# A change to a kernel

A Trainium2 kernel in Tile. Each change is traced through the code before it is run; then its result is given, and at the end why.

## The inputs

From the reference program:

~~~python
D_MODEL = 1024
BATCH = 1
SEQ = 512
DEPTH = 1
SB_HEADS = 16
SB_HEAD_DIM = 64
SB_WIDTH = SB_HEADS * SB_HEAD_DIM
RET_HEADS = 4
RET_QK_DIM = 256
RET_V_DIM = 2 * RET_QK_DIM
RET_QK_WIDTH = RET_HEADS * RET_QK_DIM
RET_V_WIDTH = RET_HEADS * RET_V_DIM
N_BRANCH = 2
BLOCK = 128
D_FF = -(-8 * D_MODEL // (3 * 256)) * 256
ROPE_BASE = 10000.0
EPS = 1e-6
N_MOD = 6
IN_SPLITS = (SB_WIDTH, 2 * SB_WIDTH, 3 * SB_WIDTH,
             3 * SB_WIDTH + RET_QK_WIDTH,
             3 * SB_WIDTH + 2 * RET_QK_WIDTH,
             3 * SB_WIDTH + 2 * RET_QK_WIDTH + RET_V_WIDTH,
             3 * SB_WIDTH + 2 * RET_QK_WIDTH + 2 * RET_V_WIDTH)
IN_WIDTH = 3 * SB_WIDTH + 2 * RET_QK_WIDTH + 2 * RET_V_WIDTH + N_BRANCH * D_MODEL
CHUNK = 64
D_MIX = D_MODEL
A_HEADS = 8
A_HEAD_DIM = 64
A_WIDTH = A_HEADS * A_HEAD_DIM
IDX_HEADS = 8
IDX_DIM = 32
TOPK_MAX = 256
B_HEADS = 4
B_KEY_DIM = 64
B_VAL_DIM = 128
B_WIDTH = B_HEADS * B_VAL_DIM
B_KEY_WIDTH = B_HEADS * B_KEY_DIM
def setup_inputs(seed=0):
    out = dict(first_inputs(seed))
    for name, value in second_inputs(seed + 1).items():
        if name != "x":
            out[name + "_2"] = value
    return out
def setup_inputs(seed=0):
    import zlib
    import numpy as np
    out = dict(_drawn_inputs(seed))
    spreads = {}
    factors = {'g_norm1': 2.819,
     'b_branch': 8.0,
     'g_norm2': 2.822,
     'b_gate_2': 8.0,
     'gla_norm_2': 6.794,
     'rel_bias_2': 3.732,
     'norm_ffn_2': 3.945,
     'norm_final_2': 2.834}
    for name, (base, spread) in spreads.items():
        noise = np.random.default_rng([zlib.crc32(name.encode()), seed]).standard_normal(out[name].shape)
        drawn = base * np.exp(spread * noise) if base else spread * noise
        out[name] = jnp.asarray(drawn.astype(out[name].dtype))
    for name, factor in factors.items():
        out[name] = (out[name] * factor).astype(out[name].dtype)
    return out
~~~

## The kernel

This version passes the check below. Parts that the changes do not touch are left out, as marked.

~~~python
from collections import deque
from contextlib import ExitStack, nullcontext
import numpy as np
import concourse.bass as bass
import concourse.tile as tile
from concourse import mybir
F32 = mybir.dt.float32
F32R = mybir.dt.float32r
BF16 = mybir.dt.bfloat16
U8 = mybir.dt.uint8
AF = mybir.ActivationFunctionType
ALU = mybir.AluOpType
PSUM = bass.MemoryType.PSUM
DRAM = bass.MemoryType.DRAM
T = 512
D = 1024
KD = D // 128
FF = 2816
KF = FF // 128
# ... lines 20 to 22 left out
C_EYE, C_CHUNK, C_GLA = 3968, 4096, 4224
C_W = 4736
def constants():
    c = np.zeros((128, C_W), np.float32)
    p = np.arange(128)
    t = np.arange(T)
    inv = np.float32(10000.0) ** (-np.arange(0, 256, 2, dtype=np.float32) / np.float32(256))
    ang = inv[:, None] * t.astype(np.float32)[None, :]
    c[:, C_COS:C_COS + T] = np.cos(ang)
    c[:, C_SIN:C_SIN + T] = np.sin(ang)
    dist = t[None, :] - p[:, None]
    for h in range(4):
        lg = np.log(1.0 - 2.0 ** (-5.0 - h))
        c[:, C_DEC + h * T:C_DEC + (h + 1) * T] = np.where(dist >= 0, np.exp(np.maximum(dist, 0) * lg), 0.0) / 16.0
    c[:, C_RST:C_RST + T] = (t % 64 != 0)[None, :]
    i = np.arange(384)
    rel = np.where(i < 256, i - 128, i - 512)
    n = np.abs(rel)
    nf = np.maximum(n, 1).astype(np.float32)
    large = 8 + (np.log(nf / np.float32(8)) / np.float32(np.log(16.0)) * np.float32(8)).astype(np.int32)
    bucket = np.where(rel > 0, 16, 0) + np.where(n < 8, n, np.minimum(large, 15))
    c[0:32, C_ONEHOT:C_ONEHOT + 384] = bucket[None, :] == np.arange(32)[:, None]
    c[:, C_EYE:C_EYE + 128] = np.eye(128)
    c[:, C_CHUNK:C_CHUNK + 128] = np.where(p[None, :] // 64 <= p[:, None] // 64, 0.0, -NEG)
    blk = (p[:, None] // 64 == p[None, :] // 64) & (p[:, None] <= p[None, :])
    c[:, C_GLA:C_GLA + T] = np.tile(blk, (1, 4))
    return c
VECS = [("c", 8), ("b_ada", 48), ("g_norm1", 8), ("b_branch", 16), ("g_norm2", 8), ("g_final", 8),
        ("norm_mix_2", 8), ("gla_norm_2", 4), ("norm_ffn_2", 8), ("b_gate_2", 2)]
VOFF = {}
_o = 0
for _n, _k in VECS:
# ... lines 55 to 61 stand in the diff
G_FILL = 2.6
# ... lines 63 to 68 stand in the diff
        self.debt = 0.0
    def add(self, key, gen):
        self.q.append((key, gen))
    def step(self):
        key, gen = self.q[0]
        try:
            self.debt -= next(gen)
        except StopIteration:
            self.q.popleft()
    def fill(self, us):
        self.debt += us
        while self.debt > 0 and self.q:
            self.step()
        if not self.q:
            self.debt = 0.0
    def has(self, key):
        return any(k == key for k, _ in self.q)
    def need(self, key):
        while self.has(key):
            self.step()
        self.debt = max(self.debt, 0.0)
    def drain(self):
        while self.q:
            self.step()
        self.debt = 0.0
def run(gen):
    for _ in gen:
        pass
def build(tc, A, dump=None):
    nc = tc.nc
    with ExitStack() as es:
# ... lines 100 to 112 stand in the diff
            return x.bitcast(F32)
        def show(name, tiles):
            if dump is not None:
                dump(nc, name, tiles)
        def split(src, hi, lo):
            nc.scalar.copy(hi, src)
            nc.vector.tensor_sub(lo, src, f(hi))
        def split_new(src, tag):
            hi = new(tag, F32R)
            lo = new(tag, F32R)
            split(src, hi, lo)
            return hi, lo
        def mm3(ps, lh, ll, rh, rl, start, stop):
            nc.tensor.matmul(ps, lh, rh, start=start, stop=False)
            nc.tensor.matmul(ps, lh, rl, start=False, stop=False)
            nc.tensor.matmul(ps, ll, rh, start=False, stop=stop)
        low_engine = {"e": nc.vector}
        def weights(w, k0, kn, c0, ncol):
            raw = wtile("raw", [128, kn, ncol], F32)
            nc.sync.dma_start(raw, w[k0 * 128:(k0 + kn) * 128, c0:c0 + ncol].rearrange("(k p) n -> p k n", p=128))
            wh = wtile("wh", [128, kn, ncol], F32R)
            wl = wtile("wl", [128, kn, ncol], F32R)
            nc.scalar.copy(wh, raw)
            low_engine["e"].tensor_tensor(out=wl, in0=raw, in1=f(wh), op=ALU.subtract)
            return wh, wl
        def ksteps(kt, step):
            return [(b, min(step, kt - b)) for b in range(0, kt, step)]
        def gemm(w, kt, c0, X, evac, n0=0, k0w=0, tag="g"):
            ps = [psum(tag) for _ in range(2)]
            for b, kn in ksteps(kt, 4):
                wh, wl = weights(w, k0w + b, kn, c0, 256)
                for n, i in ((n, i) for i in range(kn) for n in range(2)) if kt == 4 else \
                        ((n, i) for n in range(2) for i in range(kn)):
                    s, k = slice(n * 128, n * 128 + 128), b + i
                    mm3(ps[n], wh[:, i, s], wl[:, i, s], X[k][0], X[k][1], b + i == 0, b + i == kt - 1)
                    if b + i == kt - 1:
                        evac(n0 + n, ps[n])
                    yield STEP
        def gemm_tok(w, c0, X, evac):
            ps = [psum("g") for _ in range(2)]
            for k0 in (0, 4):
                wh, wl = weights(w, k0, 4, c0, 256)
                for t in range(4):
                    o = ps[t // 2][:, (t % 2) * 256:(t % 2) * 256 + 256]
                    ts = slice(t * 128, t * 128 + 128)
                    for i in range(4):
                        k = k0 + i
                        xh, xl = X[k]
                        nc.tensor.matmul(o, xh[:, ts], wh[:, i], start=k == 0 and t % 2 == 0, stop=False)
                        nc.tensor.matmul(o, xh[:, ts], wl[:, i], start=False, stop=False)
                        nc.tensor.matmul(o, xl[:, ts], wh[:, i], start=False, stop=k == KD - 1 and t % 2 == 1)
                        if k == KD - 1 and t % 2 == 1:
                            for u in (t - 1, t):
                                evac(u, ps[u // 2][:, (u % 2) * 256:(u % 2) * 256 + 256])
                        yield STEP / 2
        HS = (slice(0, 256), slice(256, 512))
        def gemm_halves(w, kt, c0, ncol, X, evac, mid=None, n0=0):
            step = 1024 // ncol
            nt = ncol // 128
            ws = [weights(w, b, kn, c0, ncol) for b, kn in ksteps(kt, step)]
            for hf in range(2):
                ps = [psum("gz"[hf]) for _ in range(nt)]
                for j, (b, kn) in enumerate(ksteps(kt, step)):
                    wh, wl = ws[j]
                    for n in range(nt):
                        s = slice(n * 128, n * 128 + 128)
                        for i in range(kn):
                            k = b + i
                            mm3(ps[n][:, 0:256], wh[:, i, s], wl[:, i, s], X[k][0][:, HS[hf]], X[k][1][:, HS[hf]],
                                k == 0, k == kt - 1)
                        if k == kt - 1:
# ... lines 184 to 189 stand in the diff
            return t
        warm = small("warm", 1)
        nc.vector.memset(warm, 0.0)
        nc.scalar.activation(warm, warm, AF.Sigmoid)
        eye = const("eye", C_EYE, 128, eng=nc.scalar)
        vrows = [new("k")[:, 0:128] for _ in range(2)]
        for i, (n, k) in enumerate(VECS):
            o = VOFF[n] - (0 if i < 3 else 64)
            nc.scalar.dma_start(vrows[i > 2][o:o + k], A[n].rearrange("(k p) -> k p", p=128))
        ones = small("ones", 1)
        nc.vector.memset(ones, 1.0)
        half = small("half", 16)
        nc.vector.memset(half, -0.5)
        def rsqrt_cols(out, src, n, scale):
            t = small("ms", 16, bufs=2)
            nc.vector.tensor_scalar(t[:, :n], src, scale, EPS, op0=ALU.mult, op1=ALU.add)
            nc.gpsimd.tensor_tensor(out=out, in0=t[:, :n], in1=half[:, :n], op=ALU.pow)
        def spread(ps, col, c0=0, n=4):
            for t in range(n):
                nc.tensor.matmul(ps[:, t * 128:t * 128 + 128], col[:, c0 + t:c0 + t + 1].to_broadcast([128, 128]), eye,
                                 start=True, stop=True)
        def colsum(ps, c0, srcs, n=4):
            for t in range(n):
                for i, s in enumerate(srcs):
                    nc.tensor.matmul(ps[:, c0 + t:c0 + t + 1], s[:, t * 128:t * 128 + 128], ones[:, 0:1],
                                     start=i == 0, stop=i == len(srcs) - 1)
        w_ada4 = A["w_ada"].rearrange("(k p) (g n) -> p k g n", p=128, n=D)
        def ada_load(k, k0):
            tag = "raw" if k0 == 0 or k % 2 == 0 else "q" if k == 1 else "wl"
            n = 2 if tag == "q" else 4
            rows = []
            for j in range(k0, k0 + 4, n):
                raw = (new(tag) if n == 2 else wtile(tag, [128, 1024], F32)).rearrange("p (k n) -> p k n", n=256)
                for g in range(2):
                    nc.sync.dma_start(raw[:, :, g * 128:g * 128 + 128], w_ada4[:, j:j + n, g, k * 128:(k + 1) * 128])
                rows += [raw[:, i] for i in range(n)]
            return rows
        xr = []
        first = ada_load(0, 0)
        for t in range(4):
            xt = wtile("wh" if t < 3 else "wl", [128, D], F32)
            nc.sync.dma_start(xt, A["x"][t * 128:(t + 1) * 128])
            xr.append(xt)
        cols = small("cols", NVEC)
        def vec_cols(b):
            n = (64, NVEC - 64)[b]
            ps = psum("o")
            nc.tensor.transpose(ps[:, 0:n], vrows[b][0:n], eye[0:n, 0:n])
            nc.vector.tensor_copy(cols[:, 64 * b:64 * b + n], ps[:, 0:n])
        vec_cols(0)
        def col(n, i):
            return cols[:, VOFF[n] + i:VOFF[n] + i + 1]
        cact = small("cact", 8)
        nc.scalar.activation(cact, cols[:, 0:8], AF.Sigmoid)
        nc.vector.tensor_mul(cact, cact, cols[:, 0:8])
        bsc1 = small("bsc1", 8)
        nc.vector.tensor_scalar(bsc1, cols[:, VOFF["b_ada"] + 8:VOFF["b_ada"] + 16], 1.0, None, op0=ALU.add)
        w_in = A["w_in"]
        mod = small("mod", 48)
        def ada_part(raws, acc):
            for k in range(KD):
                w, c = raws[k], cact[:, k:k + 1]
                if k == 0:
                    nc.vector.tensor_scalar(acc, w, c, None, op0=ALU.mult)
                else:
                    nc.vector.scalar_tensor_tensor(out=acc, in0=w, scalar=c, in1=acc, op0=ALU.mult, op1=ALU.add)
        def ada_total(acc):
            ps = psum("o")
# ... lines 258 to 260 left out
        def arrive(k):
            raws = (first if k == 0 else ada_load(k, 0)) + ada_load(k, 4)
            wr = [new("q"), new("q")]
            nc.sync.dma_start(wr[0], w_in[k * 128:(k + 1) * 128, 0:512])
            last = nc.sync.dma_start(wr[1][:, 0:256], w_in[k * 128:(k + 1) * 128, 1024:1280])
# ... lines 266 to 281 left out
            junk = wtile("wl", [128, D], F32)
# ... lines 283 to 301 left out
        def ada_pair(c):
            raws = []
            for k0 in (0, 4):
                raw = wtile("raw", [128, 4, 256], F32)
# ... lines 306 to 318 left out
        def norm_mod(x, R, a, shift, out, sl=slice(0, T)):
            t = new("t")[:, sl]
            nc.vector.scalar_tensor_tensor(out=t, in0=x[:, sl], scalar=a, in1=R, op0=ALU.mult, op1=ALU.mult)
            hi, lo = out[0][:, sl], out[1][:, sl]
            if shift is None:
                split(t, hi, lo)
            else:
                nc.scalar.activation(hi, t, AF.Identity, bias=shift)
                nc.vector.scalar_tensor_tensor(out=lo, in0=t, scalar=shift, in1=f(hi), op0=ALU.add, op1=ALU.subtract)
        def pair(tag):
            return new(tag, F32R), new(tag, F32R)
# ... lines 330 to 345 left out
        ws = {}
        def w_split(k):
            wr = coming[k][1]
            wh = wtile("wh", [128, 1024], F32R)
            wl = wtile("wl", [128, 1024], F32R)
# ... lines 351 to 363 left out
        for k in range(KD):
# ... lines 365 to 370 left out
            wh, wl = ws[k]
# ... lines 372 to 381 left out
        def q_stack(ps, out, scale=1.0):
# ... lines 383 to 389 left out
        def k_stack(ps, out):
            for e in range(2):
                hr, lr = slice(64 * e, 64 * e + 64), slice(64 - 64 * e, 128 - 64 * e)
                t, lo = new("q", F32R), new("q", F32R)
# ... lines 394 to 408 left out
        def turn(blocks, rhs, out):
            for j in range(4):
                W = (4 - j) * 128
                tp = psum("r")
                for i in range(j, 4):
                    o, src = tp[:, (i - j) * 128:(i - j) * 128 + 128], blocks[i][:, j * 128:j * 128 + 128]
# ... lines 415 to 440 left out
        qs, ks, vs = [], [], {}
# ... lines 442 to 488 left out
        for h in range(17):
# ... lines 490 to 495 left out
            if h > 0:
                at = []
# ... lines 498 to 518 left out
        P2 = {}
        def rotary(d):
            hold = {}
# ... lines 522 to 536 left out
        def proj_ret(h, orr, last=None):
            for c in range(4):
                wh, wl = weights(A["w_proj_ret"], 4 * h, 4, 256 * c, 256)
# ... lines 540 to 559 left out
        for h in range(4):
# ... lines 561 to 572 left out
            def ev_g(n, ps):
                s = new("t")
                nc.scalar.activation(s, ps, AF.Sigmoid)
# ... lines 576 to 578 left out
            for c in range(2):
                run(gemm(w_in, KD, 7168 + 512 * h + 256 * c, H, ev_g, n0=2 * c))
                if c == 0:
                    ada_next()
                    for j in range(4):
                        W = (4 - j) * 128
                        js = slice(j * 128, j * 128 + 128)
                        z = psum("z")
                        for n in range(2):
                            mm3(z[:, 0:W], rk[n][0][:, js], rk[n][1][:, js], rq[n][0][:, j * 128:T], rq[n][1][:, j * 128:T],
# ... lines 589 to 591 left out
                        sh, sl = pair("q")
                        split(s[:, 0:W], sh[:, 0:W], sl[:, 0:W])
                        sc.append((sh, sl))
            of = []
            sq = None
            for e in range(4):
                o = psum("r")
                for j in range(4):
                    W = (4 - j) * 128
                    vh, vl = vv[e // 2][j // 2]
                    c0 = (j % 2) * 256 + (e % 2) * 128
                    mm3(o[:, j * 128:T], vh[:, c0:c0 + 128], vl[:, c0:c0 + 128], sc[j][0][:, 0:W], sc[j][1][:, 0:W],
                        j == 0, j == 3)
                oe = new("q")
                nc.scalar.copy(oe, o)
                of.append(oe)
                s = new("t")
                nc.scalar.activation(s, o, AF.Square)
                if sq is not None:
                    nc.gpsimd.tensor_tensor(out=s, in0=s, in1=sq, op=ALU.add)
                sq = s
            prev = []
            def ret_norm():
                yield
                st = psum("o")
                colsum(st, 0, [sq])
                rc = small("rc", 16, bufs=2)
                rsqrt_cols(rc[:, 0:4], st[:, 0:4], 4, 1.0 / 512)
                yield
                R = psum("o")
                spread(R, rc)
                for e in range(4):
                    nc.vector.tensor_mul(of[e], of[e], R)
                    nc.gpsimd.tensor_tensor(out=of[e], in0=of[e], in1=sg[e], op=ALU.mult)
                    prev.append(split_new(of[e], "q"))
            chain = ret_norm()
            if h < 3:
                rq, rk = {}, {}
                for i, _ in enumerate(gemm(w_in, KD, 3072 + 256 * (h + 1), H, rotary(rq))):
                    if i in (2, 6, 10):
                        next(chain, None)
                ada_next()
                run(gemm(w_in, KD, 4096 + 256 * (h + 1), H, rotary(rk)))
                proj_ret(h, prev)
        gret = {}
        for i, _ in enumerate(gates(10240, 8, "p", gret)):
            if i in (2, 6, 10):
                next(chain, None)
            if i % 16 == 15:
                ada_next()
        ada_finish()
        merged = {}
        def ev_merge(n, ps):
            m1 = new("q")
            nc.sync.dma_start(m1, m1spill[n])
# ... lines 647 to 656 stand in the diff
            def upd(n, ps, sl):
                if gate is None:
                    nc.vector.tensor_add(x[n][:, sl], ps, x[n][:, sl])
                else:
                    nc.vector.scalar_tensor_tensor(out=x[n][:, sl], in0=ps, scalar=mod[:, gate + n:gate + n + 1],
                                                   in1=x[n][:, sl], op0=ALU.mult, op1=ALU.add)
            def ev(n, ps):
                upd(n, ps, slice(0, T))
                for i, g in enumerate(nstat):
                    s = new("t")
                    nc.scalar.activation(s, x[n], AF.Square, scale=1.0 if g is None else col(g, n))
                    if part[i] is not None:
                        nc.gpsimd.tensor_tensor(out=s, in0=s, in1=part[i], op=ALU.add)
                    part[i] = s
            def ev_half(n, hf, ps):
                upd(n, ps, HS[hf])
                for i, g in enumerate(nstat):
                    s = new("t")[:, 0:256]
                    nc.scalar.activation(s, x[n][:, HS[hf]], AF.Square, scale=1.0 if g is None else col(g, n))
                    tails[hf][i].append(s)
            def mid(hf):
                st = psum("o")
                for i in range(len(nstat)):
                    colsum(st, 2 * i, [part[i][:, HS[hf]]] + tails[hf][i], 2)
                finish(hf, st)
            for c in range(3):
                run(gemm(w, kt, 256 * c, X, ev, n0=2 * c, tag="z" if kt == 4 and c == 1 else "g"))
            if kt <= 8:
                gemm_halves(w, kt, 768, 256, X, ev_half, mid, n0=6)
            else:
# ... lines 687 to 690 left out
                run(gemm1(w, kt, 768, X, ev6))
                gemm_halves(w, kt, 896, 128, X, ev_half, mid, n0=7)
        def gemm1(w, kt, c0, X, evac):
            ps = psum("g")
            for b, kn in ksteps(kt, 8):
                wh, wl = weights(w, b, kn, c0, 128)
                for i in range(kn):
                    mm3(ps, wh[:, i], wl[:, i], X[b + i][0], X[b + i][1], b + i == 0, b + i == kt - 1)
                yield STEP * kn
            evac(0, ps)
        def rstd(st, c0, out, oc):
            rsqrt_cols(out[:, oc:oc + 2], st[:, c0:c0 + 2], 2, 1.0 / D)
        x2 = []
        for k in range(KD):
            xk = new("p")
            nc.sync.dma_start(xk, xspill[k])
            x2.append(xk)
# ... lines 708 to 747 stand in the diff
        def fin3(hf, st):
            rc = small("rc", 16, bufs=2)
            m1 = small("rt", 2, bufs=2)
            nc.vector.tensor_scalar(m1, st[:, 0:2], 1.0 / D, EPS, op0=ALU.mult, op1=ALU.add)
            q = small("rq", 2, bufs=2)
            nc.vector.tensor_scalar(q, m1, EPS, None, op0=ALU.mult)
            nc.vector.scalar_tensor_tensor(out=q, in0=st[:, 2:4], scalar=1.0 / D, in1=q, op0=ALU.mult, op1=ALU.add)
            nc.gpsimd.tensor_tensor(out=rc[:, 2:4], in0=q, in1=half[:, 0:2], op=ALU.pow)
            nc.gpsimd.tensor_tensor(out=rc[:, 0:2], in0=m1, in1=half[:, 0:2], op=ALU.pow)
            R = psum("r")
            spread(R[:, 256:512], rc, 2, 2)
            for k in range(KD):
                norm_mod(x2[k], R[:, 256:512], gg[:, k:k + 1], None, H3[k], HS[hf])
            spread(R[:, 0:256], rc, 0, 2)
            nc.scalar.copy(R1[:, HS[hf]], R[:, 0:256])
        joint(A["w_ffn_out"], KF, hid, x2, 40, [None, "g_final"], fin3)
        show("y", x2)
        for k in range(KD):
            nc.gpsimd.dma_start(yspill[k], x2[k])
        w2 = A["w_in_2"]
        qi = [None] * 8
        def ev_qi(n, hf, ps):
            for e in range(4):
                h = 4 * n + e
                if qi[h] is None:
                    qi[h] = new("q", F32R)
                t, r = qi[h], slice(32 * e, 32 * e + 32)
                nc.scalar.copy(t[0:32, HS[hf]], ps[r])
                nc.scalar.copy(t[32:64, HS[hf]], ps[r])
                nc.vector.tensor_sub(t[64:96, HS[hf]], ps[r], f(t[0:32, HS[hf]]))
        gemm_halves(w2, KD, 1536, 256, H3, ev_qi)
        wps = psum("g")
        for k0 in (0, 4):
            raw = wtile("raw", [128, 4, 56], F32)
            nc.sync.dma_start(raw[:, :, 0:40], w2[k0 * 128:k0 * 128 + 512, 1792:1832]
                              .rearrange("(k p) n -> p k n", p=128))
            nc.sync.dma_start(raw[:, :, 40:56], w2[k0 * 128:k0 * 128 + 512, 2856:2872]
                              .rearrange("(k p) n -> p k n", p=128))
            wh = wtile("wh", [128, 4, 96], F32R)
            wl = wtile("wl", [128, 4, 96], F32R)
            nc.gpsimd.memset(f(wh), 0.0)
            nc.gpsimd.memset(f(wl), 0.0)
            split(raw[:, :, 0:40], wh[:, :, 0:40], wl[:, :, 0:40])
            split(raw[:, :, 40:56], wh[:, :, 64:80], wl[:, :, 64:80])
            for i in range(4):
                k = k0 + i
                mm3(wps[0:96], wh[:, i], wl[:, i], H3[k][0], H3[k][1], k == 0, k == 7)
        ki = new("q", F32R)
        nc.scalar.copy(ki[0:32], wps[0:32])
        nc.scalar.copy(ki[64:96], wps[0:32])
# ... lines 798 to 801 left out
        wt = psum("o")
        for i in range(3):
            nc.tensor.transpose(wt[:, i * 8:i * 8 + 8], wig[32:40, (i + 1) * 128:(i + 2) * 128], eye[32:40, 32:40])
        nc.vector.tensor_scalar(wi, wt[:, 0:24], 1.0 / 16.0, None, op0=ALU.mult)
        chunk = const("chunk", C_CHUNK, 128)
        masks = {0: chunk}
        def index_scores(i):
            W = (i + 1) * 128
            ts = slice(i * 128, W)
            scr = new("q")
            masks[i] = scr
            for h in range(8):
                z = psum("zr"[h % 2])
# ... lines 815 to 818 left out
                if h == 0:
                    nc.vector.tensor_scalar(scr[:, 0:W], d[:, 0:W], wc, None, op0=ALU.mult)
# ... lines 821 to 935 left out
        def gla_state(n, c):
# ... lines 937 to 946 left out
            for hh in range(2):
# ... lines 948 to 950 left out
                else:
                    src = st_n[(c - 1) // 4][:, ((c - 1) % 4) * 128:((c - 1) % 4) * 128 + 128]
                    nc.vector.scalar_tensor_tensor(out=dst[rr], in0=src[rr], scalar=gl["eb", n][rr, c:c + 1],
                                                   in1=kv[rr, hh * 128:hh * 128 + 128], op0=ALU.mult, op1=ALU.add)
        def gla_inner(h):
# ... lines 956 to 960 left out
            at = new("q")
# ... lines 962 to 964 left out
        def gla_out(h):
            n, rr = h // 2, slice(64 * (h % 2), 64 * (h % 2) + 64)
            at = gl["at", h]
# ... lines 968 to 982 left out
            st = psum("o")
# ... lines 984 to 988 left out
        def gla_norm(h):
            R = psum("o")
# ... lines 991 to 1050 left out
        for c in range(2):
            bg.add("va%d" % c, va_gemm(c))
            bg.add("qk%d" % c, gemm(w2, KD, 256 * c, H3, ev_qa))
            bg.add("qk%d" % c, gemm(w2, KD, 512 + 256 * c, H3, ev_ka))
        x3 = []
        def residual():
            for k in range(KD):
                xk = new("p")
                nc.sync.dma_start(xk, yspill[k])
                nc.vector.scalar_tensor_tensor(out=xk, in0=xk, scalar=col("g_final", k), in1=R1, op0=ALU.mult,
                                               op1=ALU.mult)
                x3.append(xk)
            def ev(n, ps):
                nc.vector.tensor_add(x3[n], ps, x3[n])
            late = [cat[4 + k] for k in range(4)]
            for c in range(4):
                yield from gemm(A["w_out_2"], 4, 256 * c, late, ev, n0=2 * c, k0w=4)
        bg.add("wo", residual())
        low_engine["e"] = nc.gpsimd
        gla = gla_steps()
        wait = next(gla)
        for i, us in enumerate(topk_steps()):
# ... lines 1073 to 1075 left out
            if wait is not None and not bg.has(wait):
                wait = next(gla, None)
        low_engine["e"] = nc.vector
        while wait is not None:
            bg.need(wait)
            bg.fill(G_FILL)
            wait = next(gla, None)
# ... lines 1083 to 1088 left out
        def dsa_weights(h, out, dgs):
            for i in range(4):
                W = (i + 1) * 128
                ts = slice(i * 128, W)
                mb = new("p")
                near = min(W, 256)
                nc.gpsimd.tensor_tensor(out=mb[:, W - near:W], in0=masks[i][:, W - near:W],
                                        in1=strips[h][:, 256 - near:256], op=ALU.add)
                if W > 256:
                    nc.gpsimd.tensor_scalar(mb[:, 0:W - 256], masks[i][:, 0:W - 256], far[:, h:h + 1], None, op0=ALU.add)
                z = psum("z")
                scores(z, W, ts, qa, ka, h)
                st = small("smx", 4, bufs=4)
                mn, sm, rs = (st[:, c:c + 1] for c in range(3))
                nc.vector.tensor_tensor_reduce(out=mb[:, 0:W], in0=z[:, 0:W], in1=mb[:, 0:W], op0=ALU.add, op1=ALU.min,
                                               scale=1.0, scalar=3e38, accum_out=mn)
                nc.scalar.activation(mb[:, 0:W], mb[:, 0:W], AF.Exp, bias=mn, scale=-1.0, accum_out=sm)
                nc.vector.reciprocal(rs, sm)
                nc.scalar.activation(dgs[:, ts], eye, AF.Copy, scale=rs)
                out.append(mb)
                yield
        prev = None
        for h in range(9):
            cur = None
            if h < 8:
                bg.need("qk%d" % (h // 4))
                cur = [], new("t")
                for _ in dsa_weights(h, *cur):
                    bg.fill(D_FILL[0])
            if h > 0:
                at = []
                for _ in turn(*prev, at):
                    bg.fill(D_FILL[1])
                bg.need("va%d" % ((h - 1) // 4))
                bg.fill(D_FILL[2])
                r = weigh(at, va[(h - 1) // 4], h - 1, "p")
                if r is not None:
# ... lines 1126 to 1143 stand in the diff
            nc.gpsimd.dma_start(nf[b], bass.AP(tensor=src.tensor, offset=src.offset + b * 512, ap=[[0, 128], [1, 512]]))
        y = [[None, None] for _ in range(4)]
        sfin = small("sfin", 8)
        for b in range(2):
            ps = [psum("g"), psum("g"), psum("g"), psum("o")] if b == 0 else \
                [psum("z"), psum("z"), psum("r"), psum("r")]
            for t in range(4):
                for k in range(4):
                    nc.tensor.matmul(ps[t][:, k * 128:k * 128 + 128], x3[4 * b + k][:, t * 128:t * 128 + 128], eye,
                                     start=k == 0, stop=False)
            held = []
            def products(t, k0, kn, wh, wl):
                ts = slice(t * 128, t * 128 + 128)
                for i in range(kn):
                    k = k0 + i
                    xh, xl = hid[k]
                    nc.tensor.matmul(ps[t], xh[:, ts], wh[:, i], start=False, stop=False)
                    nc.tensor.matmul(ps[t], xh[:, ts], wl[:, i], start=False, stop=False)
                    nc.tensor.matmul(ps[t], xl[:, ts], wh[:, i], start=False, stop=k == KF - 1)
            for k0, kn in ksteps(KF, 2):
                wh, wl = weights(A["w_ffn_down_2"], k0, kn, b * 512, 512)
                if k0 < KF - 6:
                    for t in range(4):
                        products(t, k0, kn, wh, wl)
                else:
                    held.append((k0, kn, wh, wl))
            for t in range(4):
# ... lines 1171 to 1175 left out
                if b == 0:
                    nc.vector.tensor_mul(y[t][0], ps[t], nf[0])
                    nc.vector.tensor_scalar(sfin[:, 2 * t:2 * t + 1], sfin[:, 2 * t:2 * t + 1], 1.0 / D, EPS, op0=ALU.mult,
                                            op1=ALU.add)
                else:
                    sm = small("fsum", 1, bufs=2)
                    nc.vector.tensor_scalar(sm, sfin[:, 2 * t + 1:2 * t + 2], 1.0 / D, sfin[:, 2 * t:2 * t + 1], op0=ALU.mult,
                                            op1=ALU.add)
                    rc = small("rfin", 1, bufs=2)
                    nc.gpsimd.tensor_tensor(out=rc, in0=sm, in1=half[:, 0:1], op=ALU.pow)
                    nc.scalar.activation(y[t][0], y[t][0], AF.Copy, scale=rc)
                    nc.vector.scalar_tensor_tensor(out=y[t][1], in0=ps[t], scalar=rc, in1=nf[1], op0=ALU.mult, op1=ALU.mult)
                    for c in range(2):
                        nc.sync.dma_start(A["out"][t * 128:(t + 1) * 128, c * 512:c * 512 + 512], y[t][c])
NAMES = ["x", "c", "w_ada", "b_ada", "g_norm1", "w_in", "b_branch", "w_proj_sb", "w_proj_ret", "w_out", "g_norm2",
         "w_ffn_in", "w_ffn_out", "g_final", "norm_mix_2", "w_in_2", "w_gate_up_2", "b_gate_2", "gla_norm_2",
         "w_out_2", "rel_bias_2", "norm_ffn_2", "w_ffn_gate_2", "w_ffn_up_2", "w_ffn_down_2", "norm_final_2"]
# ... lines 1193 to 1201 left out
def kernel(**inputs):
# ... lines 1203 to 1206 left out
    A = {n[3:]: nc.dram_tensor(n, a.shape, F32, kind="ExternalInput").ap() for n, a in arrays.items()}
    A["out"] = nc.dram_tensor("out", (T, D), F32, kind="ExternalOutput").ap()
    with tile.TileContext(nc) as tc:
        build(tc, A)
    r = run_bass_kernel_spmd(nc, [arrays], core_ids=[0])
    return r.results[0]["out"][None]
~~~

## The check

Each version is built for the chip and then run in the instruction-level simulator with its race detector on. The run must end, and the outputs must be finite and agree with the reference within bounds. A version can fail by a data race, a semaphore race, a deadlock, NaN or inf, wrong values, a read of memory that it has not written, or a refusal by the build. The simulator fills memory that was never written with NaN and refuses most reads of bytes that still belong to an earlier tile. Tile gives a tile its slot at its first write; tiles of one tag take their slots in the order in which the code first writes them, while other ready work may be reordered; a deadlock over slots is found when the kernel is built.

## Change 1, to the kernel above

~~~diff
--- before.py
+++ after.py
@@ -55,7 +55,9 @@
     VOFF[_n] = _o
     _o += _k
 NVEC = _o
-SLOTS = {"p": 32, "q": 36, "t": 12, "k": 3, "raw": 3, "wh": 3, "wl": 3}
+SLOTS = {"p": 32, "t": 12, "k": 3}
+MIX = {"q": 36, "raw": 3, "wh": 3, "wl": 3}
+FFN = {"S": 16, "raw": 5, "wh": 3, "wl": 3}
 STEP = 0.65
 SB_FILL = (1.14, 1.12, 0.46)
 T_FILL = (1.8, 2.35, 0.74)
@@ -63,6 +65,7 @@
 D_FILL = (1.2, 0.65, 0.84)
 X_EARLY = 4
 N_DIRECT = 2
+N_PLAIN = 2
 class Feed:
     def __init__(self):
         self.q = deque()
@@ -100,13 +103,23 @@
         P = es.enter_context(tc.tile_pool(name="sb", bufs=1))
         PS = es.enter_context(tc.tile_pool(name="ps", bufs=1, space=PSUM))
         DR = es.enter_context(tc.tile_pool(name="dr", bufs=1, space=DRAM))
+        region = {}
+        def lay_out(slots):
+            if region:
+                region.pop("es").close()
+            region["es"] = ExitStack()
+            region["pool"] = region["es"].enter_context(tc.tile_pool(name="rg", bufs=1, reuse_waits="tile"))
+            region["slots"] = slots
+        es.callback(lambda: region.pop("es").close())
         def new(tag, dt=F32):
-            return P.tile([128, T], dt, tag=tag, name=tag, bufs=SLOTS[tag])
+            if tag in SLOTS:
+                return P.tile([128, T], dt, tag=tag, name=tag, bufs=SLOTS[tag])
+            return region["pool"].tile([128, T], dt, tag=tag, name=tag, bufs=region["slots"][tag])
         def psum(tag):
             n = {"g": 3, "z": 2, "r": 2, "o": 1}[tag]
             return PS.tile([128, T], F32, tag=tag, name="ps_" + tag, bufs=n)
         def wtile(tag, shape, dt):
-            return P.tile(shape, dt, tag=tag, name=tag, bufs=SLOTS[tag])
+            return region["pool"].tile(shape, dt, tag=tag, name=tag, bufs=region["slots"][tag])
         def small(name, w, dt=F32, bufs=1):
             return P.tile([128, w], dt, tag=name, name=name, bufs=bufs)
         def f(x):
@@ -184,6 +197,23 @@
                             evac(n0 + n, hf, ps[n][:, 0:256])
                 if mid is not None:
                     mid(hf)
+        def gemm_quarters(w, c0, X, evac, n0=0):
+            ws = [weights(w, b, 4, c0, 256) for b in (0, 4)]
+            for hf in range(2):
+                ps = psum("gz"[hf])
+                for n in range(2):
+                    s = slice(n * 128, n * 128 + 128)
+                    for k in range(KD):
+                        wh, wl = ws[k // 4]
+                        xh, xl = X.at(k, hf)
+                        o = ps[:, n * 256:n * 256 + 256]
+                        st, sp = n == 0 and k == 0, n == 1 and k == KD - 1
+                        nc.tensor.matmul(o, wh[:, k % 4, s], xh, start=st, stop=False, skip_group_check=True)
+                        nc.tensor.matmul(o, wh[:, k % 4, s], xl, start=False, stop=False, skip_group_check=True)
+                        nc.tensor.matmul(o, wl[:, k % 4, s], xh, start=False, stop=sp, skip_group_check=True)
+                for n in range(2):
+                    evac(n0 + n, hf, ps[:, n * 256:n * 256 + 256])
+        lay_out(MIX)
         def const(name, off, w, rows=128, eng=None):
             t = new("k")[:, 0:w] if name is None else small(name, w)
             (eng or nc.gpsimd).dma_start(t[0:rows], A["consts"][0:rows, off:off + w])
@@ -647,10 +677,11 @@
             nc.vector.tensor_add(P2[n], ps, P2[n])
             nc.vector.tensor_mul(P2[n], P2[n], gret[n])
             nc.vector.tensor_add(P2[n], P2[n], m1)
-            merged[n] = split_new(P2[n], "q")
+            merged[n] = split_new(P2[n], "p")
         proj_ret(3, prev, ev_merge)
         ada_next()
         show("merged", [merged[n] for n in range(8)])
+        lay_out(FFN)
         def joint(w, kt, X, x, gate, nstat, finish):
             part = [None] * len(nstat)
             tails = [[[] for _ in nstat] for _ in range(2)]
@@ -708,40 +739,212 @@
         a2 = small("a2", 8)
         nc.vector.scalar_tensor_tensor(out=a2, in0=mod[:, 32:40], scalar=1.0,
                                        in1=cols[:, VOFF["g_norm2"]:VOFF["g_norm2"] + 8], op0=ALU.add, op1=ALU.mult)
-        H2 = [pair("p") for _ in range(KD)]
+        class Normed:
+            def __init__(self):
+                self.X = [new("p") for _ in range(KD)]
+                self.Q = {}
+                self.S = {}
+            def quarter(self, i, j):
+                if (i, j) not in self.Q:
+                    self.Q[i, j] = [wtile("S", [128, 4, 256], F32R) for _ in range(2)]
+                return self.Q[i, j]
+            def at(self, k, hf):
+                return [x[:, k % 4] for x in self.quarter(1 + hf, 1 + k // 4)]
+            def put(self, hf, a, shift, R):
+                for k in range(KD):
+                    x = self.X[k][:, HS[hf]]
+                    nc.vector.scalar_tensor_tensor(out=x, in0=a[2][k][:, HS[hf]], scalar=a[0](k), in1=R, op0=ALU.mult,
+                                                   op1=ALU.mult)
+                    hi, lo = self.at(k, hf)
+                    if shift is None:
+                        split(x, hi, lo)
+                    else:
+                        nc.scalar.activation(hi, x, AF.Identity, bias=shift(k))
+                        nc.vector.scalar_tensor_tensor(out=lo, in0=x, scalar=shift(k), in1=f(hi), op0=ALU.add,
+                                                       op1=ALU.subtract)
+                        nc.scalar.activation(x, x, AF.Identity, bias=shift(k))
+            def sums(self):
+                def of(i, j, k):
+                    return self.X[4 * (j - 1) + k][:, HS[i - 1]]
+                t = {n: [new("t") for _ in range(2)] for n in (6, 7)}
+                tt = {n: [x.rearrange("p (k n) -> p k n", n=256) for x in t[n]] for n in t}
+                for k in range(4):
+                    a, b, c, d = of(1, 1, k), of(1, 2, k), of(2, 1, k), of(2, 2, k)
+                    s2, s3 = tt[6][k // 2][:, k % 2], tt[7][k // 2][:, k % 2]
+                    nc.vector.tensor_sub(s3, a, c)
+                    nc.vector.tensor_add(c, c, d)
+                    nc.vector.tensor_sub(s2, c, a)
+                    nc.vector.tensor_sub(a, b, s2)
+                    yield
+                for n in (6, 7, 5, 3):
+                    self.S[n] = [wtile("S", [128, 4, 256], F32R) for _ in range(2)]
+                    hi, lo = self.S[n]
+                    if n in t:
+                        for h in range(2):
+                            split(tt[n][h], hi[:, 2 * h:2 * h + 2], lo[:, 2 * h:2 * h + 2])
+                    else:
+                        for k in range(4):
+                            split(of(2 if n == 5 else 1, 1, k), hi[:, k], lo[:, k])
+                    yield
+                self.S[1], self.S[2], self.S[4] = self.Q[1, 1], self.Q[1, 2], self.Q[2, 2]
+                del self.Q[2, 1]
+        class Block:
+            def __init__(self, rows, cols, X, out, tok=False):
+                self.rows, self.cols, self.X, self.out, self.tok = rows, cols, X, out, tok
+                self.kn = len(rows[0])
+                self.raw, self.w, self.ps, self.sb = {}, {}, {}, {}
+                self.done = set()
+            def load(self, i, j):
+                t = wtile("raw", [128, self.kn, 256], F32)
+                w, c = self.cols[j - 1]
+                ks, a = self.rows[i - 1], 0
+                while a < len(ks):
+                    b = a + 1
+                    while b < len(ks) and ks[b] == ks[b - 1] + 1:
+                        b += 1
+                    nc.sync.dma_start(t[:, a:b], w[ks[a] * 128:(ks[a] + b - a) * 128, c:c + 256]
+                                      .rearrange("(k p) n -> p k n", p=128))
+                    a = b
+                self.raw[i, j] = t
+            def sub(self, out, a, b):
+                nc.gpsimd.tensor_tensor(out=out, in0=a, in1=b, op=ALU.subtract)
+            def prep(self, i):
+                raw = self.raw
+                if i == 1:
+                    self.load(1, 1)
+                    src = raw[1, 1]
+                elif i == 2:
+                    self.load(2, 1)
+                    src = raw[2, 1]
+                elif i == 6:
+                    self.load(1, 2)
+                    self.load(2, 2)
+                    t1, t3, t4 = raw[1, 1], raw[1, 2], raw[2, 1]
+                    self.sub(t1, raw[1, 2], raw[1, 1])
+                    t2 = wtile("S", [128, self.kn, 256], F32)
+                    self.sub(t2, raw[2, 2], t1)
+                    self.sub(t3, raw[2, 2], raw[1, 2])
+                    self.sub(t4, raw[2, 1], t2)
+                    self.T = {6: t2, 7: t3, 5: t1, 3: raw[2, 2], 4: t4}
+                    src = t2
+                else:
+                    src = self.T[i]
+                wh = wtile("wh", [128, self.kn, 256], F32R)
+                wl = wtile("wl", [128, self.kn, 256], F32R)
+                split(src, wh, wl)
+                self.w[i] = wh, wl
+            BANK = {1: "A", 6: "A", 5: "A", 3: "A", 2: "B", 7: "C", 4: "C"}
+            TAG = {"A": "g", "B": "z", "C": "r"}
+            def product(self, i):
+                b = self.BANK[i]
+                first, last = i in (1, 2, 7), i in (3, 2, 4)
+                if first:
+                    self.ps[b] = psum(self.TAG[b])
+                ps = self.ps[b]
+                wh, wl = self.w.pop(i)
+                sh, sl = self.X.S[i]
+                for n in range(2):
+                    o = ps[:, n * 256:n * 256 + 256]
+                    s = slice(n * 128, n * 128 + 128)
+                    for k in range(self.kn):
+                        st = first and n == 0 and k == 0
+                        sp = last and n == 1 and k == self.kn - 1
+                        if self.tok:
+                            nc.tensor.matmul(o, sh[:, k, s], wh[:, k], start=st, stop=False, skip_group_check=True)
+                            nc.tensor.matmul(o, sh[:, k, s], wl[:, k], start=False, stop=False, skip_group_check=True)
+                            nc.tensor.matmul(o, sl[:, k, s], wh[:, k], start=False, stop=sp, skip_group_check=True)
+                        else:
+                            nc.tensor.matmul(o, wh[:, k, s], sh[:, k], start=st, stop=False, skip_group_check=True)
+                            nc.tensor.matmul(o, wh[:, k, s], sl[:, k], start=False, stop=False, skip_group_check=True)
+                            nc.tensor.matmul(o, wl[:, k, s], sh[:, k], start=False, stop=sp, skip_group_check=True)
+                self.done.add(i)
+                self.after(i)
+            def after(self, i):
+                if i in (1, 6, 5):
+                    self.sb[i] = new("t")
+                    nc.scalar.copy(self.sb[i], self.ps["A"])
+                if i == 2:
+                    nc.vector.tensor_add(self.sb[1], self.ps["B"], self.sb[1])
+                    self.out(1, 1, self.sb[1])
+                if i in (5, 7) and {5, 7} <= self.done:
+                    nc.vector.tensor_add(self.sb[5], self.ps["C"], self.sb[5])
+                    self.out(2, 2, self.sb[5])
+                if i == 3:
+                    self.out(1, 2, self.ps["A"])
+                if i == 4:
+                    nc.vector.tensor_add(self.sb[6], self.ps["C"], self.sb[6])
+                    self.out(2, 1, self.sb[6])
+        def play(steps):
+            for b, i in steps[:2]:
+                b.prep(i)
+            for n, (b, i) in enumerate(steps):
+                if n + 2 < len(steps):
+                    c, j = steps[n + 2]
+                    c.prep(j)
+                b.product(i)
+                yield b, i
+        def woven(blocks):
+            steps = []
+            for n, b in enumerate(blocks):
+                if n == 0:
+                    steps += [(b, 1), (b, 2)]
+                steps += [(b, 6), (b, 7), (b, 5)]
+                if n + 1 < len(blocks):
+                    c = blocks[n + 1]
+                    steps += [(c, 1), (b, 3), (b, 4), (c, 2)]
+                else:
+                    steps += [(b, 3), (b, 4)]
+            return steps
+        X2 = Normed()
         def fin2(hf, st):
             rc = small("rc", 16, bufs=2)
             rstd(st, 0, rc, 0)
             R = psum("r")
             spread(R, rc, 0, 2)
-            for k in range(KD):
-                norm_mod(x2[k], R[:, 0:256], a2[:, k:k + 1], mod[:, 24 + k:25 + k], H2[k], HS[hf])
+            X2.put(hf, (lambda k: a2[:, k:k + 1], None, x2), lambda k: mod[:, 24 + k:25 + k], R[:, 0:256])
         joint(A["w_out"], KD, merged, x2, 16, [None], fin2)
         show("x2", x2)
-        def ffn_hidden(w_a, ca, w_u, cu, X):
-            hid = []
-            for c in range(11):
-                act = {}
-                def ev_a(n, ps, sl=slice(0, T)):
-                    s = new("t")
-                    if n not in act:
-                        act[n] = new("t")
-                    nc.scalar.activation(s[:, sl], ps, AF.Sigmoid)
-                    nc.vector.tensor_mul(act[n][:, sl], ps, s[:, sl])
-                def ev_u(n, ps):
-                    nc.vector.tensor_mul(act[n], ps, act[n])
-                    i = len(hid)
-                    hid.append(split_new(act[n], "p" if i < 4 else "q"))
-                if c == 0:
-                    gemm_halves(w_a, KD, ca, 256, X, lambda n, hf, ps: ev_a(n, ps, HS[hf]))
-                else:
-                    run(gemm(w_a, KD, ca + 256 * c, X, ev_a))
-                run(gemm(w_u, KD, cu + 256 * c, X, ev_u))
-            return hid
-        hid = ffn_hidden(A["w_ffn_in"], 0, A["w_ffn_in"], FF, H2)
+        def ffn_hidden(wa, ca, wu, cu, X):
+            hid = [new("p") for _ in range(2 * N_PLAIN)]
+            sums = X.sums()
+            act = {}
+            def ev_a(n, hf, ps):
+                s = new("t")[:, 0:256]
+                if n not in act:
+                    act[n] = new("t")
+                nc.scalar.activation(s, ps, AF.Sigmoid)
+                nc.vector.tensor_mul(act[n][:, HS[hf]], ps, s)
+            def ev_u(n, hf, ps):
+                nc.vector.tensor_mul(hid[n][:, HS[hf]], ps, act[n][:, HS[hf]])
+            for c in range(N_PLAIN):
+                gemm_quarters(wa, ca + 256 * c, X, ev_a, n0=2 * c)
+                gemm_quarters(wu, cu + 256 * c, X, ev_u, n0=2 * c)
+                for _ in range(4):
+                    next(sums, None)
+            run(sums)
+            blocks = []
+            for s in range(N_PLAIN, 11):
+                hold = {}
+                hid += [new("p") for _ in range(2)]
+                def out(i, j, c, s=s, hold=hold):
+                    if j == 1:
+                        g = new("t")
+                        nc.scalar.activation(g, c, AF.Sigmoid)
+                        (nc.vector if i == 1 else nc.gpsimd).tensor_tensor(out=c, in0=c, in1=g, op=ALU.mult)
+                    hold[i, j] = c
+                    if (i, 1) in hold and (i, 2) in hold:
+                        for e in range(2):
+                            es = slice(e * 256, e * 256 + 256)
+                            nc.vector.tensor_mul(hid[2 * s + e][:, HS[i - 1]], hold[i, 2][:, es], hold[i, 1][:, es])
+                blocks.append(Block((range(0, 4), range(4, 8)), ((wa, ca + 256 * s), (wu, cu + 256 * s)), X, out))
+            for _ in play(woven(blocks)):
+                pass
+            lay_out(MIX)
+            return [split_new(h, "p" if i < 2 else "q") for i, h in enumerate(hid)]
         gg = small("gg", 8)
         nc.vector.tensor_mul(gg, cols[:, VOFF["g_final"]:VOFF["g_final"] + 8],
                              cols[:, VOFF["norm_mix_2"]:VOFF["norm_mix_2"] + 8])
+        hid = ffn_hidden(A["w_ffn_in"], 0, A["w_ffn_in"], FF, X2)
         H3 = [pair("p") for _ in range(KD)]
         yspill = DR.tile([KD, 128, T], F32, name="yspill")
         R1 = new("k")
@@ -1126,18 +1329,18 @@
                     cat[(h - 1) // 2] = r
             prev = cur
         bg.drain()
+        lay_out(FFN)
         show("cat", [cat[n] for n in range(8)])
-        H4 = [pair("p") for _ in range(KD)]
+        X4 = Normed()
         def fin4(hf, st):
             rc = small("rc", 16, bufs=2)
             rstd(st, 0, rc, 0)
             R = psum("r")
             spread(R, rc, 0, 2)
-            for k in range(KD):
-                norm_mod(x3[k], R[:, 0:256], col("norm_ffn_2", k), None, H4[k], HS[hf])
+            X4.put(hf, (lambda k: col("norm_ffn_2", k), None, x3), None, R[:, 0:256])
         joint(A["w_out_2"], 4, cat, x3, None, [None], fin4)
         show("x4", x3)
-        hid = ffn_hidden(A["w_ffn_gate_2"], 0, A["w_ffn_up_2"], 0, H4)
+        hid = ffn_hidden(A["w_ffn_gate_2"], 0, A["w_ffn_up_2"], 0, X4)
         nf = [new("k"), new("k")]
         src = A["norm_final_2"]
         for b in range(2):
~~~

### Trace

1. Hunks in order.
 a. `SLOTS` keeps p 32, t 12, k 3. `MIX` gets q 36, raw/wh/wl 3 each; `FFN` gets S 16, raw 5, wh 3, wl 3. `N_PLAIN = 2` is new.
 b. `lay_out` closes the region pool and opens another; `new` and `wtile` take region tags from it.
 c. `gemm_quarters` puts two 256-column outputs in one PSUM bank (g, then z). `lay_out(MIX)` runs at the start.
 d. `merged` goes to p instead of q, then `lay_out(FFN)`.
 e. `Normed`, `Block`, `play`, `woven`: seven-product scheme, tags S, raw, wh, wl, t, p and banks g, z, r. `ffn_hidden` is rewritten, ending with `lay_out(MIX)` and a split of 22 tiles.
 f. The tail makes `lay_out(FFN)`, `X4`, and the second `ffn_hidden` call.

2. Space of the two layouts. A q tile is 512*4 = 2048 B, a weight tile 4*256*4 = 4096 B. MIX: 36*2048 + 9*4096 = 73728 + 36864 = 110592 B. FFN: (16+5+3+3)*4096 = 110592 B. They are equal, and the old allocation held the same 110592 B beside p, t and k. Growth is nil.

3. Does `merged` fit in p? The names printed as p are the gates `gret` (8), and x2 (8) afterwards; P2 and H have their allocation in lines left out. After `joint` starts: merged 16, x2 8, `X2.X` 8 = 32 of 32. That fits exactly, and `merged` is released by the last half of `joint`. During the merge itself the count depends on unseen lines, so nothing is concluded there.

4. Does any region tile outlive its region? The q tiles before `lay_out(FFN)` are `m1` and `prev`, both consumed by `proj_ret(3, prev, ev_merge)`. S tiles are read only by work that the code issues before `lay_out(MIX)`. No later printed line reads an old region tile. How the builder orders the change of pools rests on `reuse_waits="tile"`.

5. `gemm_quarters` and `has_written`. For one bank, the only start is `n == 0 and k == 0`. For n=1, k=0 the columns 256..511 have clear bits, so the first product overwrites and the rest add. The Trainium skill's PSUM page names exactly this idiom: `first_mm` on the first matmul of the bank only, disjoint columns. Closed.

6. Algebra of the seven products. With a, b = token half 1 and c, d = token half 2: s3 = a-c, c becomes c+d (S1), s2 = S1-a, a becomes b-s2 (S4). Weights: t1 = B12-B11, t2 = B22-t1, t3 = B22-B12, t4 = B21-t2. Bank A gathers P1, P6, P5, P3, which is C12. Copy after 1 plus P2 is C11. Copy after 5 plus P7 is C22. Copy after 6 plus P7 plus S-product A22*(B21-t2) is C21, the sign being taken up by t4. `S[3]` comes from `of(1,1,k)` = S4 and `S[5]` from `of(2,1,k)` = S1. Values agree.

7. `woven` interleaves (c,1) between (b,5) and (b,3). Could the start flag of c clear b's bits? `self.ps[b] = psum(self.TAG[b])` is per block, and g has 3 bufs, so c's bank A is another bank. Bank C (r) of b is finished by 4 before c's 7. No clash.

8. S slots: four quarters are 8 tiles, `self.S[6], [7], [5], [3]` are 8 more: 16 of 16. `t2` needs a seventeenth. Quarter (2,1) has no product in the blocks; its last reads are in the plain gemms, so 2 slots free up, and each t2 dies at the split and the t4 subtraction. Raw: block b holds 4, `prep(c,1)` takes the fifth, `prep(c,2)` comes after prep(b,5) has read t1, so one is free. Both work out.

9. `subtract` on GpSimd works on SBUF tiles only, and `out` for i == 2 multiplies `sb` tiles, not PSUM. For (1,2) the PSUM tile is read by VectorE with one PSUM input. Legal.

10. p during the blocks: x2 8 + `X.X` 8 + hid 4 = 20, then the `X.X` tiles die at the end of `sums`, and hid grows to 22: 30 of 32.

11. Now the closing split: `return [split_new(h, "p" if i < 2 else "q") for i, h in enumerate(hid)]`. hid has 2*N_PLAIN = 4 entries plus 2 for each s in 2..10, i.e. 18, so 22 = KF. For i=0: hi, lo bring p to 32. h0 dies, leaving 31. For i=1: hi takes 32, and lo1 needs a slot while h1 must stay alive for it. Is this a deadlock? Splits with i >= 2 write q tiles, are ready independently, and release h2, a p slot. So p can get out if such work is taken ahead.

12. q for the same split. i = 2..21 is 20 entries, each with hi and lo: 40 tiles. `MIX = {"q": 36, ...}` after the fresh `lay_out(MIX)` gives 36. The removed code had `"p" if i < 4 else "q"`: 18 entries, 36 tiles, exactly the 36 slots. The new bound leaves 4 tiles too many.

13. Can four q tiles be released in time? Run it: i=2 takes q slots 1, 2; i=3 slots 3, 4; the middle, i=11, slots 19, 20; i=19 slots 35, 36. i=20 wants 37 and 38. The readers of `hid` are in `joint(A["w_ffn_out"], KF, hid, ...)`. Its c loop runs `gemm(w, kt, 256*c, X, ev, ...)` for three c, each over k = 0..21, and then `gemm1` and `gemm_halves` read all k again. So hi/lo of hid[2] has its last read in `gemm_halves(w, kt, 896, ...)`, half 1. That lies after the first gemm, whose k=20 product needs hid[20].

14. The cycle: hi of hid[20] waits for a q slot; a q slot waits for the last reader of an earlier hid tile; that reader is a matmul in the last half. Its accumulation and the update of `x2` follow k=20 products in the same PSUM group. `X[20][0]` in that group is the tile that has no slot. No reordering helps, since all 40 tiles must be live together. Slots cannot be borrowed from p, since the tag is fixed per tile.

15. The second call, with X4, repeats the same count: `products` reads `hid[k]` for b = 0 and b = 1, 40 q tiles against 36. It is reached only after the first.

16. Weighing. Step 12 to 14 is certain on every schedule and is found when slots are assigned, before any instruction runs. The p squeeze of step 11 is second and has a way out. The pool change of step 4 is only an open matter of the builder. The forecast is a slot deadlock found at build, in tag q, at the split of the first FFN's hidden tiles.

Verdict before the run: it deadlocks (chance of passing: 4 in 100).

### Result

The version deadlocked.

~~~text
DeadlockException: Deadlock detected!
Tile q_10896 (needed by I-10898, InstTensorCopy from kernel.py::131) is waiting for a slot of tag 'q' (without tag= or offset=, a tile's tag is its name) of pool 'rg' (bufs=36); all of that tag's slots are held by q_10824, q_10825, q_10828, q_10829, q_10832, q_10833, q_10836, q_10837, q_10840, q_10841, q_10844, q_10845, q_10848, q_10849, q_10852, q_10853, q_10856, q_10857, q_10860, q_10861, q_10864, q_10865, q_10868, q_10869, q_10872, q_10873, q_10876, q_10877, q_10880, q_10881, q_10884, q_10885, q_10888, q_10889, q_10892, q_10893.
Tile wh_11168 (needed by I-11170, InstTensorCopy from kernel.py::148) is waiting for a slot of tag 'wh' (without tag= or offset=, a tile's tag is its name) of pool 'rg' (bufs=3); all of that tag's slots are held by wh_11076, wh_11108, wh_11138.
Tile ps_g_11105 (needed by I-11124, InstMatmult from kernel.py::139) is waiting for a slot of tag 'g' of pool 'ps' (bufs=3); all of that tag's slots are held by ps_g_10922, ps_g_10923, ps_g_11104.
Tile raw_11256 (needed by I-11257, InstDMACopy from kernel.py::145) is waiting for a slot of tag 'raw' (without tag= or offset=, a tile's tag is its name) of pool 'rg' (bufs=3); all of that tag's slots are held by raw_11166, raw_11196, raw_11226.
If the tiles on a line above must be live at the same time, raise bufs= for their tag or give some of them another tag.
  line 1412, in kernel: with tile.TileContext(nc) as tc:
~~~

## Trying a fix

Steps 12 to 14 found it: `q_10896` is the hi half of `hid[20]`, refused by tag q of pool `rg` (bufs=36), whose 36 holders are the splits of `hid[2]` to `hid[19]`. Four hidden tiles must go to p; the one `return` serves both calls.

~~~diff
--- before.py
+++ after.py
@@ -941,5 +941,5 @@
                 pass
             lay_out(MIX)
-            return [split_new(h, "p" if i < 2 else "q") for i, h in enumerate(hid)]
+            return [split_new(h, "p" if i < 4 else "q") for i, h in enumerate(hid)]
         gg = small("gg", 8)
         nc.vector.tensor_mul(gg, cols[:, VOFF["g_final"]:VOFF["g_final"] + 8],
~~~

Eighteen pairs fill q's 36 slots exactly. Tag p starts the split with `x2` 8 plus 22 plain tiles; its second pair must wait, but ready q splits free plain tiles, as they did before this deadlock. Afterwards `x2` 8, four pairs 8 and `H3` 16 make 32 of 32, as in the passing kernel. No byte is added. The remaining risks are the second call, the region change and the numerics, none of which the first run reached. Chance of passing: 86 in 100.

The patched version passed the check.

The run confirms the q count: with `i < 4` the build ends and the outputs agree; the patched version was not run on a chip. It cures the fault; the third and fourth pairs may now wait for freed p slots, as the second already did. It gives back the four p slots that the lower boundary had left free, so tag p is full again while `H3` is live. The forecast's "none of which the first run reached" is false of the region change: the 36 holders already had slots in the pool `rg` that the closing `lay_out(MIX)` had reopened. One `return` serves both calls, so no other place needs mending.

## Why change 1 failed

The deciding rule is printed in the message: tiles of one tag that must be live together may not outnumber its `bufs`. The counts come from the code. Before the change the boundary `"p" if i < 4 else "q"` matched the q total exactly, so a boundary two entries lower could not fit a q of the same size. The other tags that wait are likely later projection work backed up behind the missing hidden tile.

On a chip. The build stops while the instructions are being ordered, so no program exists and nothing reaches a chip.

The trace in hindsight. Steps 12 and 13 decided it, and they hold: the first blocked entry and the holders are the ones they name. Step 14 reaches the right end by a wrong link: in the last half the read of `hid[2]` comes before the k=20 product of its own PSUM group, so that group does not hold it back. The first `gemm` of `joint` does: its two g banks wait for `hid[20]`, and the second `gemm`, which also reads `hid[2]`, needs two banks where g has one left. The message shows that wait on tag g.

Step 3 left the p count during the merge to lines not printed, and step 4 left the change of pools to the builder; the patched version, which keeps both, passes the check. It also supports the way out in step 11 for the p squeeze: it splits four entries into p, with 30 slots already taken, and still builds. The second call named in step 15 runs the same split function and so takes the same boundary; whether it would deadlock by itself was not run.

To carry over. When a change moves tiles from one tag to another, count for each of the two tags the tiles that must be live together against its `bufs`; a hi/lo pair counts as two, and a list that a later loop rereads to its end is live as a whole where that later loop cannot finish with any entry before the earlier one has read the last entry, as here for want of g banks.
